# A change to a kernel

A Trainium2 kernel in raw Bass. Each change is traced through the code before it is run; then its result is given, and at the end why.

## The inputs

From the reference program:

~~~python
D_MODEL = 1024
BATCH = 1
SEQ = 256
DEPTH = 1
N_HEADS = 16
HEAD_DIM = 64
ATTN_WIDTH = N_HEADS * HEAD_DIM
MOBA_BLOCK = 256
MOBA_TOPK = 3
Q_CHUNK = 16
SSD_EXPAND = 2
D_INNER = SSD_EXPAND * D_MODEL
SSD_HEAD_DIM = 64
SSD_HEADS = D_INNER // SSD_HEAD_DIM
N_GROUPS = 4
HEADS_PER_GROUP = SSD_HEADS // N_GROUPS
D_STATE = 128
CONV_K = 4
SSD_CHUNK = 128
D_XBC = D_INNER + 2 * N_GROUPS * D_STATE
N_BRANCHES = 2
COL_Q = ATTN_WIDTH
COL_K = 2 * ATTN_WIDTH
COL_V = 3 * ATTN_WIDTH
COL_Z = COL_V + D_INNER
COL_XBC = COL_Z + D_XBC
COL_DT = COL_XBC + SSD_HEADS
N_IN = COL_DT + N_BRANCHES * D_MODEL
N_EXPERTS = 32
TOP_K = 4
D_FF = D_MODEL
SWIGLU_LIMIT = 7.0
SWIGLU_ALPHA = 1.702
MOE_BLOCK = 256
NORM_EPS = 1e-6
NEG_INF = -1e30
kernel_name = 'hybrid_moba_ssd_gated_moe'
_drawn_inputs = setup_inputs
def setup_inputs(seed: int = 0) -> dict:
    key = jax.random.key(seed)
    ks = jax.random.split(key, 24)
    def nrm(k, shape, scale):
        return jax.random.normal(k, shape, jnp.float32) * scale
    dt0 = jnp.exp(jax.random.uniform(ks[8], (DEPTH, SSD_HEADS), jnp.float32,
                                     minval=math.log(1e-3), maxval=math.log(1e-1)))
    return {
        'x': nrm(ks[0], (BATCH, SEQ, D_MODEL), 1.0),
        'ln1_w': 1.0 + nrm(ks[1], (DEPTH, D_MODEL), 0.01),
        'w_in': nrm(ks[2], (DEPTH, D_MODEL, N_IN), D_MODEL ** -0.5),
        'gate_b': nrm(ks[3], (DEPTH, N_BRANCHES, D_MODEL), 0.01),
        'q_norm_w': 1.0 + nrm(ks[4], (DEPTH, HEAD_DIM), 0.01),
        'k_norm_w': 1.0 + nrm(ks[5], (DEPTH, HEAD_DIM), 0.01),
        'conv_w': nrm(ks[6], (DEPTH, CONV_K, D_XBC), CONV_K ** -0.5),
        'conv_b': nrm(ks[7], (DEPTH, D_XBC), 0.01),
        'dt_bias': dt0 + jnp.log(-jnp.expm1(-dt0)),
        'a_log': jnp.log(jax.random.uniform(ks[9], (DEPTH, SSD_HEADS), jnp.float32, minval=1.0, maxval=16.0)),
        'd_skip': 1.0 + nrm(ks[10], (DEPTH, SSD_HEADS), 0.01),
        'ssd_norm_w': 1.0 + nrm(ks[11], (DEPTH, D_INNER), 0.01),
        'w_o_attn': nrm(ks[12], (DEPTH, ATTN_WIDTH, D_MODEL), ATTN_WIDTH ** -0.5),
        'w_o_ssd': nrm(ks[13], (DEPTH, D_INNER, D_MODEL), D_INNER ** -0.5),
        'w_out': nrm(ks[14], (DEPTH, D_MODEL, D_MODEL), D_MODEL ** -0.5),
        'ln2_w': 1.0 + nrm(ks[15], (DEPTH, D_MODEL), 0.01),
        'w_router': nrm(ks[16], (DEPTH, D_MODEL, N_EXPERTS), D_MODEL ** -0.5),
        'b_router': nrm(ks[17], (DEPTH, N_EXPERTS), 0.01),
        'w_gate_up': nrm(ks[18], (DEPTH, N_EXPERTS, D_MODEL, 2 * D_FF), D_MODEL ** -0.5),
        'b_gate_up': nrm(ks[19], (DEPTH, N_EXPERTS, 2 * D_FF), 0.01),
        'w_down': nrm(ks[20], (DEPTH, N_EXPERTS, D_FF, D_MODEL), D_FF ** -0.5),
        'b_down': nrm(ks[21], (DEPTH, N_EXPERTS, D_MODEL), 0.01),
    }
def setup_inputs(seed=0):
    import zlib
    import numpy as np
    out = dict(_drawn_inputs(seed))
    spreads = {}
    factors = {'gate_b': 7.106,
     'q_norm_w': 6.051,
     'k_norm_w': 3.749,
     'd_skip': 2.798,
     'ssd_norm_w': 2.691,
     'b_gate_up': 8.0,
     'b_down': 8.0}
    for name, (base, spread) in spreads.items():
        noise = np.random.default_rng([zlib.crc32(name.encode()), seed]).standard_normal(out[name].shape)
        drawn = base * np.exp(spread * noise) if base else spread * noise
        out[name] = jnp.asarray(drawn.astype(out[name].dtype))
    for name, factor in factors.items():
        out[name] = (out[name] * factor).astype(out[name].dtype)
    return out
~~~

## The kernel

This version passes the check below. Parts that the changes do not touch are left out, as marked.

~~~python
from contextlib import ExitStack
import concourse.bass as bass
from concourse import mybir
F32 = mybir.dt.float32
F32R = mybir.dt.float32r
I32 = mybir.dt.int32
U32 = mybir.dt.uint32
ALU = mybir.AluOpType
ACT = mybir.ActivationFunctionType
AX = mybir.AxisListType
P = 128
T = 256
NT = T // P
D = 1024
KD = D // P
HEADS, HD = 16, 64
INNER = 2048
SH, SP_ = 32, 64
G, HG = 4, 8
NC_ = 2
EXPERTS, TOPK = 32, 4
FF = 1024
EPS = 1e-6
COL_V, COL_Z, COL_XBC, COL_DT, COL_G = 2048, 3072, 5120, 8192, 8224
ROWS = 64
OVER = T * TOPK // ROWS
TABLE = EXPERTS + OVER + 1
# ... lines 28 to 33 stand in the diff
PRODUCTS = (
    [("q", 0), ("q", 1), ("k", 0), ("k", 1), ("v", 0), ("v", 1)]
    + [("ga", 0), ("ga", 1), ("gs", 0), ("gs", 1)]
    + [("xbc", j) for j in range(6)]
    + [("woa", 0), ("woa", 1)]
    + [("z", g) for g in range(G)]
    + [("wos", 0), ("wos", 1), ("wout", 0), ("wout", 1)]
)
INDEX = {pr: n for n, pr in enumerate(PRODUCTS)}
SLABS_OF = [4 if kind == "wos" else 2 for kind, _ in PRODUCTS]
# ... lines 44 to 49 stand in the diff
    TURNS[name] = len(TURN_SPLIT)
    TURN_SPLIT.extend([split] * count)
_turns("h", 4, True)
for _j in range(2):
    _turns(("q", _j), 2, False)
for _j in range(2):
    _turns(("k", _j), 2, False)
# ... lines 57 to 65 left out
XS, BT, CT, BTOK, CBM, EE, XDT, XDEC, XSD = 0, 4096, 5120, 6144, 6656, 7680, 9728, 10240, 10752
# ... lines 67 to 69 left out
HALF, SUM, GM, UC, SIG, T1, ACTV = 3072, 3584, 4096, 4352, 4608, 4864, 5120
ROUTE, BRAW, BDOWN = 5376, 7168, 9216
OVT = 5376
WORK = 11264
def decoder_layer(nc, x, ln1_w, w_in, gate_b, q_norm_w, k_norm_w, conv_w, conv_b, dt_bias, a_log,
                  d_skip, ssd_norm_w, w_o_attn, w_o_ssd, w_out, ln2_w, w_router, b_router,
                  w_gate_up, b_gate_up, w_down, b_down, out):
    x_d = x[0].rearrange("(t p) d -> p t d", p=P)
    out_d = out[0].rearrange("(t p) d -> p t d", p=P)
    def slab_source(n, s):
        kind, j = PRODUCTS[n]
        w, col = {
            "q": (w_in, N * j), "k": (w_in, 1024 + N * j), "v": (w_in, COL_V + N * j),
            "ga": (w_in, COL_G + N * j), "gs": (w_in, COL_G + D + N * j),
            "xbc": (w_in, COL_XBC + N * j), "z": (w_in, COL_Z + N * j),
            "woa": (w_o_attn, N * j), "wos": (w_o_ssd, N * j), "wout": (w_out, N * j),
# ... lines 86 to 93 stand in the diff
            return ctx.enter_context(nc.sbuf_tensor(name, shape, dt))
        def sem(name):
            return ctx.enter_context(nc.semaphore(name))
        raw = sb("raw", [P, RAW, 4, N])
        w_hi = sb("w_hi", [P, RING, 4, N], F32R)
        w_lo = sb("w_lo", [P, RING, 4, N], F32R)
        part_a = sb("part_a", [P, 2, 2048], F32R)
        part_b = sb("part_b", [P, 8192], F32R)
        work = sb("work", [P, WORK])
# ... lines 103 to 120 left out
        pu = ctx.enter_context(nc.psum_tensor("pu", [P, 4, N], F32))
        pt = ctx.enter_context(nc.psum_tensor("pt", [P, 2, N], F32))
        pa = ctx.enter_context(nc.psum_tensor("pa", [P, N], F32))
        pb = ctx.enter_context(nc.psum_tensor("pb", [P, N], F32))
        raw_in = [sem(f"raw_in{i}") for i in range(RAW)]
# ... lines 126 to 134 left out
        hi_ready = sem("hi_ready")
        lo_ready = sem("lo_ready")
        slab_used = sem("slab_used")
# ... lines 138 to 211 left out
        bsel_ready = sem("bsel_ready")
        gather_out = sem("gather_out")
        gather_read = sem("gather_read")
        ptab_out = sem("ptab_out")
        ptab_ready = sem("ptab_ready")
        grow_ready = sem("grow_ready")
        unit_out = sem("unit_out")
        unit_read = sem("unit_read")
        half_ready = sem("half_ready")
        gm_ready = sem("gm_ready")
        sig_ready = sem("sig_ready")
# ... lines 223 to 227 left out
        d_hi = sem("d_hi")
# ... lines 229 to 233 left out
        def w(at, n, *shape):
            v = work[:, at:at + n]
# ... lines 236 to 250 left out
        pt_all = pt[:, :, :].rearrange("p a n -> p (a n)")
        xeT = part_b[:, 0:1024].rearrange("p (k r) -> p k r", k=KD)
        actT = part_b[:, 1024:2048].rearrange("p (k r) -> p k r", k=KD)
        d_parts = [part_b[:, 2048 + 1024 * i:3072 + 1024 * i] for i in range(2)]
        b_gu = part_b[0:64, 4096:6144]
        p_rt = part_b[:, 6144:6400]
        p_tr = part_b[:, 6400:6656].rearrange("p (t r) -> p t r", t=NT)
        b_sel = part_b[0:64, 6656:6784]
# ... lines 259 to 271 left out
        def _(sp):
            sp.dma_start(resid[:, :, :], x_d).then_inc(x_in, 16)
            g = 0
            for n in range(len(PRODUCTS)):
                for s in range(SLABS_OF[n]):
                    if g >= RAW:
                        sp.wait_ge(lo_ready, g - RAW + 1)
                    sp.dma_start(raw[:, g % RAW, :, :], slab_source(n, s)).then_inc(raw_in[g % RAW], 16)
# ... lines 280 to 286 stand in the diff
            sp.wait_ge(tables, 2)
            n_over = sp.value_load(over_i[0:1, 0:1], min_val=0, max_val=OVER)
            with sp.If(n_over > 0):
                sp.wait_ge(over_tables, 1)
                with sp.Fori(EXPERTS, n_over + EXPERTS) as i:
                    e = sp.value_load(over_i[0:1, bass.ds(i - (EXPERTS - 1), 1)], min_val=0, max_val=EXPERTS - 1)
                    expert(i, e)
            sp.wait_ge(final, 2)
            sp.dma_start(out_d, mixed[:, :, :]).then_inc(out_done, 16)
            sp.wait_ge(out_done, 16)
        @block.gpsimd
        def _(pool):
# ... lines 299 to 301 left out
            for j, src in enumerate((dt_bias, a_log, d_skip)):
                pool.dma_start(head_row[:, j, :], src.partition_broadcast(P).rearrange("p a d -> p (a d)")).then_inc(params_in, 16)
            for j, src in enumerate((q_norm_w, k_norm_w)):
# ... lines 305 to 307 left out
            def link(ins):
                step[0] += 1
                ins.then_inc(pool_step, 1)
                pool.wait_ge(pool_step, step[0])
# ... lines 312 to 325 left out
            link(pool.iota(iota_i[:, :], pattern=[[0, 2], [1, ROWS]], base=0, channel_multiplier=0))
# ... lines 327 to 344 left out
            for n in range(NC_ * G):
# ... lines 346 to 357 left out
                else:
                    pool.nop().then_inc(xdt_ready, 1)
# ... lines 360 to 369 left out
            for i in range(2):
                pool.dma_start(work[32 * i:32 * i + 32, BRAW:BRAW + 2048], b_gate_up[0]).then_inc(bias_in, 16)
            pool.dma_start(work[0:32, BDOWN:BDOWN + 1024], b_down[0]).then_inc(bias_in, 16)
            pool.dma_start(w(LN2, D), ln2_w.partition_broadcast(P).rearrange("p a d -> p (a d)")).then_inc(ln_in, 16)
        @block.tensor
        def _(pe):
            def split_products(dst, stat_parts, move_parts, first, last):
                passes = [(0, 0), (0, 1), (1, 0)]
                for q, (a, b) in enumerate(passes):
                    last_mm = pe.matmul(dst, stat_parts[a], move_parts[b], start=first and q == 0, stop=last and q == 2)
                return last_mm
            def product(n):
# ... lines 382 to 390 left out
                for s in range(SLABS_OF[n]):
                    g = FIRST_SLAB[n] + s
                    pe.wait_ge(lo_ready, g + 1)
                    for t in range(4 if kind == "xbc" else NT):
                        for kk in range(4):
                            k = 4 * s + kk
                            if kind == "xbc":
                                dst = pu[:, base + t // 2, T * (t % 2):T * (t % 2 + 1)]
                                cols = slice(P * t, P * (t + 1))
                                for q, (a, b) in enumerate([(0, 0), (0, 1), (1, 0)]):
                                    mm = pe.matmul(dst, (w_hi, w_lo)[a][:, g % RING, kk, cols], hT[b][:, k, :],
                                                   start=k == 0 and q == 0 and t % 2 == 0, stop=k == k_tiles - 1 and q == 2,
                                                   skip_group_check=t % 2 == 1)
                            else:
                                mm = split_products(pu[:, base + t, :], [m[:, k, P * t:P * (t + 1)] for m in moving],
                                                    [w_hi[:, g % RING, kk, :], w_lo[:, g % RING, kk, :]],
                                                    k == 0, k == k_tiles - 1)
                    mm.then_inc(slab_used, 1)
                pe.wait_ge(slab_used, FIRST_SLAB[n] + SLABS_OF[n])
                pe.nop().then_inc(prod_out, 1)
            def turn(n, blocks):
# ... lines 412 to 415 left out
                for q, b in enumerate(blocks):
                    mm = pe.transpose(pt[:, n % 2, P * q:P * (q + 1)], b, ident[:, :])
                mm.then_inc(turn_out, 1)
            def turns_of_tokens(first, src, count):
                for r in range(count):
                    turn(first + r, [src(t, 2 * r + m) for m in range(2) for t in range(NT)])
# ... lines 422 to 429 left out
            for t in range(NT):
                for k in range(KD):
                    for q in range(4):
                        mm = pe.matmul(pb[:, SH * t:SH * (t + 1)], hT[q // 2][:, k, P * t:P * (t + 1)],
                                       (small_hi, small_lo)[q % 2][:, k, :], start=k == 0 and q == 0, stop=k == KD - 1 and q == 3)
            mm.then_inc(dt_out, 1)
# ... lines 436 to 445 left out
            pe.matmul(pb[:, 320:352], ones[:, :], dtb[:, 8, 0:SH], start=True, stop=True).then_inc(cs_out, 1)
# ... lines 447 to 453 left out
            def scores(hd):
# ... lines 455 to 460 left out
                rows = slice(HD * r, HD * (r + 1))
                pe.matmul(pt[:, hd % 2, 0:P], qT[rows, m, 0:P], kT[rows, m, 0:P], start=True, stop=True)
                pe.matmul(pt[:, hd % 2, P:3 * P], qT[rows, m, P:T], kT[rows, m, :], start=True, stop=True).then_inc(scores_out, 1)
            def turn_probs(hd):
# ... lines 465 to 468 left out
                for q in range(3):
                    mm = pe.transpose(pa[:, P * q:P * (q + 1)], pr[:, P * (0, 1, 2)[q]:P * (q + 1)], ident[:, :])
                mm.then_inc(probs_turned, 1)
            def values(hd):
# ... lines 473 to 479 left out
                rows = slice(HD * r, HD * (r + 1))
                cols = slice(HD * hd, HD * (hd + 1))
                pe.matmul(pb[rows, 0:P], v_sb[:, 0, cols], p_t[:, 0:P], start=True, stop=True)
                pe.matmul(pb[rows, P:T], v_sb[:, 0, cols], p_t[:, P:2 * P], start=True, stop=False)
                pe.matmul(pb[rows, P:T], v_sb[:, 1, cols], p_t[:, 2 * P:3 * P], start=False, stop=True).then_inc(pv_out, 1)
# ... lines 485 to 493 left out
            def xbc_turns(j):
                first = TURNS[("xbc", j)]
                if j == 0:
                    pe.wait_ge(scores_read, HEADS)
                for r in range(2):
                    for m in range(2):
                        pe.wait_ge(silu_done, 4 * j + 2 * r + m + 1)
                    n = first + r
                    if n >= 2:
                        pe.wait_ge(turn_hi, n - 1)
                    for m in range(2):
                        for t in range(NT):
                            mm = pe.transpose(pt[:, n % 2, T * t + P * m:T * t + P * (m + 1)],
                                              w(SILU + T * m, T)[:, P * t:P * (t + 1)], ident[:, :])
                    mm.then_inc(turn_out, 1)
# ... lines 509 to 516 left out
            for n in range(NC_ * G):
                c, g = divmod(n, G)
                mm = pe.matmul(pt_all[:, P * n:P * (n + 1)], bT[:, g, P * c:P * (c + 1)], cT[:, g, P * c:P * (c + 1)],
                               start=True, stop=True)
            mm.then_inc(cb_out, 1)
            def sums(n):
# ... lines 523 to 527 left out
                for hh in range(HG):
                    a = dtb[:, 8, SH * c + HG * g + hh:SH * c + HG * g + hh + 1].broadcast_to([P, P])
                    mm = pe.matmul(pt_all[:, P * hh:P * (hh + 1)], a, upper[:, :], start=True, stop=True)
                mm.then_inc(csb_out, 1)
            sums(0)
            for n in range(NC_ * G):
# ... lines 534 to 541 left out
                for hh in range(HG):
                    mm = pe.matmul(pa[:, SP_ * hh:SP_ * (hh + 1)], m_b[:, hh, :], w(XDT, N)[:, SP_ * hh:SP_ * (hh + 1)],
                                   start=True, stop=True)
                if c == 0:
                    mm.then_inc(y_out, 1)
                    if g >= 1:
                        pe.wait_ge(state_ready, g)
                    pe.matmul(pb[:, :], b_tok[:, g, :], w(XDEC, N), start=True, stop=True).then_inc(state_out, 1)
                else:
                    pe.wait_ge(state_ready, G)
                    pe.matmul(pb[:, :], cT[:, g, P:T], state[:, g, :], start=True, stop=True).then_inc(y_out, 1)
# ... lines 553 to 578 left out
            for t in range(NT):
                for k in range(KD):
                    for q in range(4):
                        mm = pe.matmul(pb[:, EXPERTS * t:EXPERTS * (t + 1)], oT[q // 2][:, k, P * t:P * (t + 1)],
                                       (small_hi, small_lo)[q % 2][:, k, :], start=k == 0 and q == 0, stop=k == KD - 1 and q == 3)
            mm.then_inc(logits_out, 1)
# ... lines 585 to 587 left out
            pe.matmul(pb[:, 64:96], strict, m_sel[:, 0, :], start=True, stop=True)
            pe.matmul(pb[:, 96:128], strict, m_sel[:, 1, :], start=True, stop=False)
            pe.matmul(pb[:, 96:128], ones[:, :], m_sel[:, 0, :], start=False, stop=True)
            for t in range(NT):
                pe.matmul(pb[:, 128:160], ones[:, :], m_sel[:, t, :], start=t == 0, stop=t == NT - 1)
            for t in range(NT):
                mm = pe.transpose(pa[0:EXPERTS, P * t:P * (t + 1)], gate[:, t, 0:EXPERTS], ident[:, :])
            mm.then_inc(rank_out, 1)
            pe.wait_ge(weights_tc, 1)
            pe.wait_ge(bias_in, 48)
            for t in range(NT):
                for hf in range(2):
                    mm = pe.matmul(pu[:, 2 * t + hf, :], w(ROUTE + 640, T)[0:EXPERTS, P * t:P * (t + 1)],
                                   w(BDOWN, D)[0:EXPERTS, N * hf:N * (hf + 1)], start=True, stop=True)
            mm.then_inc(acc_open, 1)
            def gather(half, before):
                before()
                for kk in range(4):
                    k = 4 * half + kk
                    for part in range(2):
                        for t in range(NT):
                            mm = pe.matmul(pb[:, P * kk + ROWS * part:P * kk + ROWS * (part + 1)],
                                           h2s[part][:, t, P * k:P * (k + 1)], p_tr[:, t, 0:ROWS],
                                           start=t == 0, stop=t == NT - 1)
# ... lines 612 to 618 stand in the diff
                            mm = pe.matmul(pu[:, 2 * t + hf, :], p_rt[:, P * t:P * (t + 1)],
                                           d_parts[part][:, N * hf:N * (hf + 1)], start=False, stop=True,
# ... lines 621 to 651 stand in the diff
                    pe.nop().then_inc(turn_start, 1)
                    act = work[0:ROWS, ACTV:ACTV + 256]
                    for m in range(2):
                        mm = pe.transpose(pa[:, ROWS * (2 * j + m):ROWS * (2 * j + m + 1)], act[:, P * m:P * (m + 1)],
                                          ident[0:ROWS, 0:ROWS])
                    mm.then_inc(at_out, 1)
                gate_up(0)
                combine(i)
                for t in range(NT):
                    pe.transpose(pb[:, P * t:P * (t + 1)], p_tr[:, t, :].bitcast(F32), ident[:, :])
                for t in range(NT):
                    mm = pe.matmul(pb[0:ROWS, T:T + 1], p_tr[:, t, 0:ROWS].bitcast(F32), gate[:, t, bass.ds(i, 1)],
                                   start=t == 0, stop=t == NT - 1)
                mm.then_inc(ptab_out, 1)
                for v in range(1, 4):
                    gate_up(v)
                    turn_act(v - 1)
                def before_a():
                    pe.wait_ge(p_ready, i + (2 + shift))
                    pe.wait_ge(ptab_ready, i + 1)
                    pe.wait_ge(grow_ready, i + 1)
# ... lines 673 to 690 stand in the diff
                tile(i, 0)
            n_over = pe.value_load(over_i[0:1, 0:1], min_val=0, max_val=OVER)
            with pe.If(n_over > 0):
                gather(0, lambda: (pe.wait_ge(p_ready, EXPERTS + 2), pe.wait_ge(gather_read, 2 * EXPERTS + 2)))
                gather(1, lambda: pe.wait_ge(gather_read, 2 * EXPERTS + 3))
                with pe.Fori(EXPERTS, n_over + EXPERTS) as i:
                    tile(i, 1)
            combine(n_over + EXPERTS)
        @block.scalar
        def _(act):
            step = [0]
            def link(ins):
                step[0] += 1
                ins.then_inc(act_step, 1)
                act.wait_ge(act_step, step[0])
            def hi(g):
                act.wait_ge(raw_in[g % RAW], 16 * (g // RAW + 1))
                if g >= RING:
                    act.wait_ge(slab_used, g - RING + 1)
                act.activation(w_hi[:, g % RING, :, :], raw[:, g % RAW, :, :], ACT.Copy).then_inc(hi_ready, 1)
# ... lines 711 to 713 left out
            def turned(n, dst, shape=None):
                act.wait_ge(turn_out, n + 1)
                src = pt[:, n % 2, :]
                act.activation(dst, src.rearrange("p (a b) -> p a b", a=shape) if shape else src, ACT.Copy).then_inc(turn_hi, 1)
            def norm(at, src, out_stat, done_before):
# ... lines 719 to 722 left out
                act.activation(stat[:, out_stat + 2:out_stat + 4], stat[:, out_stat:out_stat + 2], ACT.Sqrt,
                               bias=eps[:, 0:1], scale=1.0 / D).then_inc(root, 1)
# ... lines 725 to 731 left out
            act.activation(small_hi[:, :, :], w_small[:, :, :], ACT.Copy).then_inc(small_split_hi, 1)
            def qk(n):
# ... lines 734 to 741 left out
                act.activation(stat[:, 32:48], stat[:, 0:16], ACT.Sqrt, bias=eps[:, 0:1], scale=1.0 / HD).then_inc(root, 1)
# ... lines 743 to 754 left out
            act.activation(conv_col[:, :], pa[:, 0:120], ACT.Copy).then_inc(conv_cols, 1)
# ... lines 756 to 762 left out
            for j in range(2):
# ... lines 764 to 767 left out
                act.activation(v_sb[:, :, N * j:N * (j + 1)], pu[:, base:base + 2, :], ACT.Copy).then_inc(read_act, 1)
                act.wait_ge(read_act, j + 1)
                act.nop().then_inc(v_ready, 1)
                if j == 0:
                    qk_turned(3)
            def exps(hd):
# ... lines 774 to 776 left out
                act.activation(pr[:, 0:P], pr[:, 0:P], ACT.Exp, bias=stat[:, st:st + 1], scale=SCALE,
                               accum_out=stat[:, st + 2:st + 3]).then_inc(exp_done, 1)
                act.activation(pr[:, P:3 * P], pr[:, P:3 * P], ACT.Exp, bias=stat[:, st + 1:st + 2], scale=SCALE,
                               accum_out=stat[:, st + 3:st + 4]).then_inc(exp_done, 1)
            def probs_back(hd):
# ... lines 782 to 784 left out
                act.activation(w(PT + 3 * P * (hd % 2), 3 * P), pa[:, 0:3 * P], ACT.Copy).then_inc(pt_ready, 1)
            def o_part(hd):
                if hd % 2 == 1:
                    m = hd // 2
                    act.wait_ge(pv_out, hd + 1)
                    act.activation(oT[0][:, m, :], pb[:, 0:T], ACT.Copy).then_inc(o_hi, 1)
            def gates(n):
# ... lines 792 to 795 left out
                act.activation(v, v, ACT.Sigmoid).then_inc(gate_ready, 1)
# ... lines 797 to 808 left out
            def silus(j):
                for m in range(4):
                    u = 4 * j + m
                    act.wait_ge(conv_done, u + 1)
                    src = w(CONV + T * (u % 2), T)
                    if j < 4:
                        if u >= 2:
                            act.wait_ge(turn_out, TURNS[("xbc", 0)] + u // 2)
                        dst = w(SILU + T * (u % 2), T)
# ... lines 818 to 834 left out
            for n in range(NC_ * G):
                decay(n)
                if 1 <= n <= G:
                    act.wait_ge(state_out, n)
                    act.activation(state[:, n - 1, :], pb[:, :], ACT.Copy).then_inc(state_ready, 1)
                if n == 1 or n == 4:
                    split(INDEX[("woa", n // 4)] + 1)
            for g in range(G):
                n = INDEX[("z", g)]
                split(n + 1, range(RING) if g == G - 1 else None)
# ... lines 845 to 848 left out
                act.nop().then_inc(silu_z, 1)
# ... lines 850 to 854 left out
                act.activation(stat[:, 8 + 2 * g:10 + 2 * g], stat[:, 2 * g:2 * g + 2], ACT.Sqrt,
                               bias=eps[:, 0:1], scale=1.0 / N).then_inc(gated_root, 1)
                for r in range(2):
                    turned(TURNS[("z", g)] + r, yT[0][:, 4 * g + 2 * r:4 * g + 2 * r + 2, :], 2)
            split(INDEX[("wos", 0)], [RING])
# ... lines 860 to 867 left out
            act.activation(small_hi[:, :, :], w_small[:, :, :], ACT.Copy).then_inc(small_split_hi, 1)
            act.wait_ge(bias_in, 48)
            act.activation(b_gu, work[0:64, BRAW:BRAW + 2048], ACT.Copy).then_inc(bias_hi, 1)
            act.wait_ge(x2_ready, 2)
            norm(N2SQ, resid, 16, 6)
            for t in range(NT):
                act.wait_ge(h2_ready, t + 1)
                act.activation(h2s[0][:, t, :], w(H2, 2048, NT)[:, t, :], ACT.Copy).then_inc(h2_hi, 1)
# ... lines 876 to 879 left out
            act.activation(ex, ex, ACT.Exp).then_inc(route_exp, 1)
            act.wait_ge(rank_out, 1)
            act.activation(w(ROUTE + 640, T)[0:EXPERTS, :], pa[0:EXPERTS, 0:T], ACT.Copy).then_inc(weights_tc, 1)
            def gathered(half, count):
                act.wait_ge(gather_out, count)
                act.activation(xeT[:, 4 * half:4 * half + 4, :], pb[:, :].rearrange("p (k r) -> p k r", k=4),
# ... lines 886 to 924 stand in the diff
                tile(i, 0)
            n_over = act.value_load(over_i[0:1, 0:1], min_val=0, max_val=OVER)
            with act.If(n_over > 0):
                gathered(0, 2 * EXPERTS + 3)
                gathered(1, 2 * EXPERTS + 4)
# ... lines 930 to 935 stand in the diff
            def link(ins):
                step[0] += 1
                ins.then_inc(dve_step, 1)
                dve.wait_ge(dve_step, step[0])
            def lo(g):
                dve.wait_ge(hi_ready, g + 1)
                dve.tensor_tensor(w_lo[:, g % RING, :, :], raw[:, g % RAW, :, :], w_hi[:, g % RING, :, :],
                                  ALU.subtract).then_inc(lo_ready, 1)
# ... lines 944 to 946 left out
            def turned_lo(n, dst, hi_part):
                dve.wait_ge(turn_hi, n + 1)
                dve.tensor_tensor(dst, pt[:, n % 2, :].rearrange("p (a b) -> p a b", a=2), hi_part, ALU.subtract).then_inc(turn_lo, 1)
# ... lines 950 to 961 left out
            dve.tensor_tensor(small_lo[:, :, :], w_small[:, :, :], small_hi[:, :, :], ALU.subtract).then_inc(small_split, 1)
            dve.wait_ge(params_in, 16 * 7)
            link(dve.tensor_tensor(qk_row[:, 1, :], qk_row[:, 0, :], qk_row[:, 1, :], ALU.mult))
            def qk(n):
# ... lines 966 to 977 left out
                if kind == "q":
                    dve.tensor_tensor(qn, src, r, ALU.mult).then_inc(read_dve, 1)
                    dve.wait_ge(read_dve, n + 1)
                    dve.nop().then_inc(qk_ready, 1)
# ... lines 982 to 989 left out
            link(dve.tensor_tensor(dtb[:, 0, :].rearrange("p (t h) -> p t h", t=NT), pb[:, 0:64].rearrange("p (t h) -> p t h", t=NT), b2, ALU.add))
# ... lines 991 to 1008 left out
            link(dve.tensor_copy(dtb[:, 5, :], pb[:, 256:320]))
            dve.tensor_tensor(dtb[:, 6, 0:SH], pb[:, 320:352], dtb[:, 5, 0:SH], ALU.subtract).then_inc(decay_ready, 1)
# ... lines 1011 to 1016 left out
            def masked(hd):
# ... lines 1018 to 1022 left out
                dve.tensor_tensor(pr, pt[:, hd % 2, 0:3 * P], mask[:, :], ALU.add).then_inc(scores_read, 1)
# ... lines 1024 to 1034 left out
            def o_part(hd):
                if hd % 2 == 1:
                    m = hd // 2
                    dve.wait_ge(o_hi, m + 1)
                    dve.tensor_tensor(oT[1][:, m, :], pb[:, 0:T], oT[0][:, m, :], ALU.subtract).then_inc(o_lo, 1)
            def gates(n):
# ... lines 1041 to 1049 left out
                dve.nop().then_inc(row_used, 1)
                dve.nop().then_inc(gate_sum, 1)
# ... lines 1052 to 1063 left out
            def convolve(j):
# ... lines 1065 to 1069 left out
                for m in range(4):
                    u = 4 * j + m
                    src = pu[:, 2 * (n % 2) + m // 2, T * (m % 2):T * (m % 2 + 1)]
# ... lines 1073 to 1085 left out
                dve.nop().then_inc(read_dve, 1)
# ... lines 1087 to 1092 left out
            def decay(n):
# ... lines 1094 to 1100 left out
                dve.tensor_tensor(e, pt_all.rearrange("p (h l) -> p h l", l=P), cs, ALU.subtract).then_inc(csb_read, 1)
                dve.wait_ge(csb_read, n + 1)
                dve.tensor_scalar(e, e, 0.0, None, ALU.min).then_inc(decay_arg, 1)
            def y_sum(n):
# ... lines 1105 to 1108 left out
                if c == 1:
                    ec = dtb[:, 10, HG * g:HG * (g + 1)].rearrange("p (h a) -> p h a", a=1).broadcast_to([P, HG, SP_])
                    tmp = w(XDEC, N, HG)
                    link(dve.tensor_tensor(tmp, pb[:, :].rearrange("p (h q) -> p h q", h=HG), ec, ALU.mult))
# ... lines 1113 to 1136 left out
            for g in range(G):
                n = INDEX[("z", g)]
                split(n + 1, range(RING) if g == G - 1 else None)
# ... lines 1140 to 1152 left out
                dve.nop().then_inc(row_used, 1)
                for q in range(2):
                    kk = slice(4 * g + 2 * q, 4 * g + 2 * q + 2)
                    turned_lo(TURNS[("z", g)] + q, yT[1][:, kk, :], yT[0][:, kk, :])
# ... lines 1157 to 1165 left out
            split(INDEX[("wos", 0)], [RING])
# ... lines 1167 to 1174 left out
            dve.tensor_tensor(small_lo[:, :, :], w_small[:, :, :], small_hi[:, :, :], ALU.subtract).then_inc(small_split, 1)
            dve.wait_ge(bias_hi, 1)
            dve.tensor_tensor(b_gu[32:64, :], work[32:64, BRAW:BRAW + 2048], b_gu[32:64, :], ALU.subtract).then_inc(bias_split, 1)
# ... lines 1178 to 1186 left out
            for t in range(NT):
                dve.wait_ge(h2_hi, t + 1)
                dve.tensor_tensor(h2s[1][:, t, :], w(H2, 2048, NT)[:, t, :], h2s[0][:, t, :], ALU.subtract).then_inc(h2_split, 1)
# ... lines 1190 to 1200 left out
            link(dve.tensor_tensor(logit, pb[:, 0:64].rearrange("p (t e) -> p t e", t=NT),
# ... lines 1202 to 1207 left out
            dve.tensor_tensor(ex, top[:, :, 0:TOPK], top[:, :, 0:1].broadcast_to([P, NT, TOPK]), ALU.subtract).then_inc(route_exp_arg, 1)
# ... lines 1209 to 1225 left out
            dve.tensor_tensor(w(ROUTE + 512, P), upper[:, :], ident[:, :], ALU.subtract).then_inc(chosen, 1)
            dve.wait_ge(rank_out, 1)
            rk = w(ROUTE + 64, 64, NT)
            link(dve.tensor_scalar(rk, pb[:, 64:128].rearrange("p (t e) -> p t e", t=NT), 1.0, None, ALU.add))
            link(dve.tensor_tensor(rk, rk, m_sel, ALU.mult))
            link(dve.tensor_scalar(slot[:, :, 0:EXPERTS], rk, -1.0, None, ALU.add))
            link(dve.tensor_copy(count[:, :], pb[:, 128:160]))
            dve.nop().then_inc(tables, 1)
            link(dve.tensor_scalar(rk[:, 0, :], count[:, :], ROWS + 0.5, None, ALU.is_gt))
            for q in (2, 3):
                link(dve.scalar_tensor_tensor(rk[:, 0, :], count[:, :], ROWS * q + 0.5, rk[:, 0, :], ALU.is_gt, ALU.add))
# ... lines 1237 to 1247 stand in the diff
                for t in range(NT):
                    ins = dve.tensor_scalar(p_tr[:, t, :], iota_r[:, :], slot[:, t, bass.ds(i, 1)], None, ALU.is_equal)
                ins.then_inc(p_ready, 1)
            def bias_select(i):
# ... lines 1252 to 1260 stand in the diff
                    s_ = work[0:ROWS, SUM:SUM + N]
                    dve.tensor_tensor(s_, pt[0:ROWS, v % 2, :], work[0:ROWS, HALF:HALF + N], ALU.add).then_inc(unit_read, 1)
                    dve.wait_ge(unit_read, i * 6 + (v + 7))
                    gu = s_.rearrange("p (f two) -> p f two", two=2)
                    dve.tensor_scalar(work[0:ROWS, GM:GM + 256], gu[:, :, 0], LIMIT, None, ALU.min).then_inc(gm_ready, 1)
                    dve.tensor_scalar(work[0:ROWS, UC:UC + 256], gu[:, :, 1], LIMIT, -LIMIT, ALU.min, ALU.max)
                def swiglu(v):
                    dve.wait_ge(sig_ready, i * 4 + (v + 1))
                    if v == 0:
                        dve.wait_ge(ptab_ready, i + 1)
                        dve.tensor_copy(g_row[:, :], pb[0:ROWS, T:T + 1]).then_inc(grow_ready, 1)
                        dve.wait_ge(grow_ready, i + 1)
                    if v >= 1:
                        dve.wait_ge(at_out, i * 4 + v)
                    dve.scalar_tensor_tensor(work[0:ROWS, T1:T1 + 256], work[0:ROWS, GM:GM + 256], g_row[:, 0:1],
                                             work[0:ROWS, SIG:SIG + 256], ALU.mult, ALU.mult).then_inc(over_step, 1)
                    dve.wait_ge(over_step, i * 4 + (v + 1))
                    dve.scalar_tensor_tensor(work[0:ROWS, ACTV:ACTV + 256], work[0:ROWS, UC:UC + 256], 1.0,
                                             work[0:ROWS, T1:T1 + 256], ALU.add, ALU.mult).then_inc(act_ready, 1)
                def at_lo_part(j):
# ... lines 1281 to 1307 stand in the diff
            n_over = dve.value_load(over_i[0:1, 0:1], min_val=0, max_val=OVER)
            with dve.If(n_over > 0):
                flags = w(OVT, 96)
                number = w(OVT + 96, 96)
                passes = w(OVT + 192, 96)
                which = w(OVT + 288, 96)
                slots = w(OVT + 384, 96)
                values_ = w(OVT + 480, 16)
                pick = work[:, OVT + 512:OVT + 512 + 16 * 96].rearrange("p (j m) -> p j m", j=OVER)
                prod = work[:, OVT + 2048:OVT + 2048 + 16 * 96].rearrange("p (j m) -> p j m", j=OVER)
                def along(a):
                    return a.rearrange("p (b m) -> p b m", b=1).broadcast_to([P, OVER, 96])
                for q in (1, 2, 3):
                    cut = slice(32 * (q - 1), 32 * q)
                    link(dve.tensor_scalar(flags[:, cut], count[:, :], ROWS * q + 0.5, None, ALU.is_gt))
                    link(dve.memset(passes[:, cut], float(ROWS * q)))
# ... lines 1324 to 1332 left out
                for t in range(NT):
                    for q in (1, 2, 3):
                        link(dve.tensor_scalar(slots[:, 32 * (q - 1):32 * q], slot[:, t, 0:EXPERTS], float(-ROWS * q), None, ALU.add))
# ... lines 1336 to 1339 left out
                    link(dve.tensor_tensor(prod, pick, along(slots), ALU.mult))
                    link(dve.tensor_reduce(gate[:, t, EXPERTS:EXPERTS + OVER], prod, AX.X, ALU.add))
                dve.nop().then_inc(over_tables, 1)
                dve.wait_ge(gather_out, 2 * EXPERTS + 2)
                one_hot(EXPERTS)
                bias_select(EXPERTS)
# ... lines 1346 to 1351 stand in the diff
                                  ALU.add).then_inc(final, 1)
_INS = ["x", "ln1_w", "w_in", "gate_b", "q_norm_w", "k_norm_w", "conv_w", "conv_b", "dt_bias", "a_log",
        "d_skip", "ssd_norm_w", "w_o_attn", "w_o_ssd", "w_out", "ln2_w", "w_router", "b_router",
        "w_gate_up", "b_gate_up", "w_down", "b_down"]
def kernel(**inputs):
    import numpy as _np
# ... lines 1358 to 1365 left out
    args.append(nc.dram_tensor("out_0", (1, T, D), F32, kind="ExternalOutput").ap())
# ... lines 1367 to 1369 left out
~~~

## The check

Each version is built for the chip and then run in the instruction-level simulator with its race detector on. The run must end, and the outputs must be finite and agree with the reference within bounds. A version can fail by a data race, a semaphore race, a deadlock, NaN or inf, wrong values, a read of memory that it has not written, or a refusal by the build. The simulator fills memory that was never written with NaN and refuses most reads of bytes that still belong to an earlier tile.

## Change 1, to the kernel above

~~~diff
--- before.py
+++ after.py
@@ -28,6 +28,8 @@
 N = 512
 RAW, RING = 4, 3
 SLABS = 12
+NATIVE = RAW - 1
+SPLIT_SLABS = SLABS * (RAW - 1) // RAW
 SCALE = HD ** -0.5
 MASKED = -1e30
 LIMIT, ALPHA = 7.0, 1.702
@@ -44,6 +46,8 @@
 FIRST_SLAB = [sum(SLABS_OF[:n]) for n in range(len(PRODUCTS))]
 MIXER_SLABS = sum(SLABS_OF)
 READ_BY_ACT = [kind in ("v", "z") for kind, _ in PRODUCTS]
+def splits_before(s):
+    return s // RAW * (RAW - 1) + s % RAW
 TURNS = {}
 TURN_SPLIT = []
 def _turns(name, count, split):
@@ -86,8 +90,8 @@
         }[kind]
         return w[0, 4 * P * s:4 * P * (s + 1), col:col + N].rearrange("(k p) n -> p k n", p=P)
     def expert_slab_source(e, s):
-        w, u = (w_gate_up, s // 2) if s < 8 else (w_down, s // 2 - 4)
-        rows = w[0, bass.ds(e, 1), 4 * P * (s % 2):4 * P * (s % 2 + 1), N * u:N * (u + 1)]
+        w, u, half = (w_gate_up, s // 2, s % 2) if s < 8 else (w_down, s % 2, s // 2 - 4)
+        rows = w[0, bass.ds(e, 1), 4 * P * half:4 * P * (half + 1), N * u:N * (u + 1)]
         return rows.rearrange("a (k p) n -> p (a k) n", p=P)
     with ExitStack() as ctx:
         def sb(name, shape, dt=F32):
@@ -280,7 +284,10 @@
                     g += 1
             def expert(i, e):
                 for s in range(SLABS):
-                    sp.wait_ge(lo_ready, i * SLABS + (MIXER_SLABS + s - RAW + 1))
+                    if s % RAW == NATIVE:
+                        sp.wait_ge(slab_used, i * SLABS + (MIXER_SLABS + s - RAW + 1))
+                    else:
+                        sp.wait_ge(lo_ready, i * SPLIT_SLABS + (MIXER_SLABS + splits_before(s - RAW) + 1))
                     sp.dma_start(raw[:, s % RAW, :, :], expert_slab_source(e, s)).then_inc(raw_in[s % RAW], 16)
             with sp.Fori(0, EXPERTS) as i:
                 expert(i, i)
@@ -612,7 +619,6 @@
                 mm.then_inc(gather_out, 1)
             def combine(i):
                 pe.wait_ge(unit_read, i * 6 + 6)
-                pe.wait_ge(d_hi, i * 2 + 2)
                 for t in range(NT):
                     for hf in range(2):
                         for part in range(2):
@@ -621,31 +627,31 @@
                                            skip_group_check=True)
                 mm.then_inc(combined, 1)
             def tile(i, shift):
-                def unit_slab(v, s, operand, first, last):
-                    g = 2 * v + s
-                    slot_ = (MIXER_SLABS + g) % RING
-                    pe.wait_ge(lo_ready, i * SLABS + (MIXER_SLABS + g + 1))
-                    for kk in range(4):
-                        for part, ring in enumerate((w_hi, w_lo)):
-                            mm = pe.matmul(pt[:, v % 2, :], operand[:, 4 * s + kk, :], ring[:, slot_, kk, :],
-                                           start=first and s == 0 and kk == 0 and part == 0,
-                                           stop=last and s == 1 and kk == 3 and part == 1)
+                def slab(s, bank, operand, first, last):
+                    half = s % 2 if s < 8 else s // 2 - 4
+                    if s % RAW == NATIVE:
+                        pe.wait_ge(raw_in[NATIVE], i * (16 * SLABS // RAW) + 16 * ((MIXER_SLABS + s) // RAW + 1))
+                        for kk in range(4):
+                            mm = pe.matmul(pt[:, bank, :], operand[:, 4 * half + kk, :].bitcast(F32), raw[:, NATIVE, kk, :],
+                                           start=first and kk == 0, stop=last and kk == 3)
+                    else:
+                        pe.wait_ge(lo_ready, i * SPLIT_SLABS + (MIXER_SLABS + splits_before(s) + 1))
+                        for kk in range(4):
+                            for part, ring in enumerate((w_hi, w_lo)):
+                                mm = pe.matmul(pt[:, bank, :], operand[:, 4 * half + kk, :], ring[:, s % RAW, kk, :],
+                                               start=first and kk == 0 and part == 0, stop=last and kk == 3 and part == 1)
                     mm.then_inc(slab_used, 1)
-                def done(v):
-                    pe.wait_ge(slab_used, i * SLABS + (MIXER_SLABS + 2 * v + 2))
-                    pe.nop().then_inc(unit_out, 1)
+                    if last:
+                        pe.wait_ge(slab_used, i * SLABS + (MIXER_SLABS + s + 1))
+                        pe.nop().then_inc(unit_out, 1)
                 def gate_up(v):
-                    if v < 2:
-                        pe.wait_ge(unit_read, i * 6 + 6)
-                    else:
-                        pe.wait_ge(unit_read, i * 6 + (v + 5))
                     if v == 0:
                         pe.wait_ge(bsel_ready, i + (1 + shift))
                         pe.wait_ge(gather_read, i * 2 + (2 + 2 * shift))
+                    pe.wait_ge(unit_read, i * 6 + (v + 5))
                     pe.matmul(pt[:, v % 2, :], b_sel, b_gu[:, N * v:N * (v + 1)], start=True, stop=False)
                     for s in range(2):
-                        unit_slab(v, s, xeT, False, True)
-                    done(v)
+                        slab(2 * v + s, v % 2, xeT, False, s == 1)
                 def turn_act(j):
                     pe.wait_ge(act_ready, i * 4 + (j + 1))
                     pe.wait_ge(at_lo, i * 4 + (j + 4))
@@ -673,18 +679,19 @@
                 gather(0, before_a)
                 pe.wait_ge(unit_read, i * 6 + 9)
                 pe.wait_ge(at_lo, i * 4 + 6)
-                unit_slab(4, 0, actT, True, True)
+                slab(8, 0, actT, True, False)
+                pe.wait_ge(unit_read, i * 6 + 10)
+                slab(9, 1, actT, True, False)
                 gather(1, lambda: pe.wait_ge(gather_read, i * 2 + (3 + 2 * shift)))
                 turn_act(3)
                 pe.wait_ge(at_lo, i * 4 + 8)
-                unit_slab(4, 1, actT, True, True)
-                done(4)
-                pe.wait_ge(unit_read, i * 6 + 10)
-                for s in range(2):
-                    unit_slab(5, s, actT, True, True)
-                done(5)
+                slab(10, 0, actT, False, True)
+                slab(11, 1, actT, False, True)
             pe.wait_ge(bias_split, 1)
             pe.wait_ge(tables, 3)
+            for bank in range(2):
+                mm = pe.matmul(pt[:, bank, :], b_sel, b_gu[:, 0:N], start=True, stop=True)
+            mm.then_inc(unit_out, 6)
             gather(0, lambda: pe.wait_ge(p_ready, 1))
             gather(1, lambda: pe.wait_ge(gather_read, 1))
             with pe.Fori(0, EXPERTS) as i:
@@ -886,39 +893,53 @@
                                ACT.Copy).then_inc(gather_read, 1)
             def tile(i, shift):
                 def hi_part(s):
-                    g = MIXER_SLABS + s
-                    act.wait_ge(raw_in[g % RAW], i * (16 * SLABS // RAW) + 16 * (g // RAW + 1))
-                    act.wait_ge(slab_used, i * SLABS + (g - RING + 1))
-                    act.activation(w_hi[:, g % RING, :, :], raw[:, g % RAW, :, :], ACT.Copy).then_inc(hi_ready, 1)
+                    act.wait_ge(raw_in[s % RAW], i * (16 * SLABS // RAW) + 16 * ((MIXER_SLABS + s) // RAW + 1))
+                    act.wait_ge(slab_used, i * SLABS + (MIXER_SLABS + s - RAW + 1))
+                    act.activation(w_hi[:, s % RAW, :, :], raw[:, s % RAW, :, :], ACT.Copy).then_inc(hi_ready, 1)
+                def half(v):
+                    act.wait_ge(unit_out, i * 6 + (v + 7))
+                    act.activation(work[0:ROWS, HALF:HALF + N], pt[ROWS:P, v % 2, :], ACT.Copy).then_inc(half_ready, 1)
+                def sigmoid(v):
+                    act.wait_ge(gm_ready, i * 4 + (v + 1))
+                    act.activation(work[0:ROWS, SIG:SIG + 256], work[0:ROWS, GM:GM + 256], ACT.Sigmoid,
+                                   scale=ALPHA).then_inc(sig_ready, 1)
+                def one_hot_turned():
+                    act.wait_ge(ptab_out, i + 1)
+                    act.activation(p_rt, pb[:, 0:T], ACT.Copy).then_inc(ptab_ready, 1)
                 def at_hi_part(j):
                     act.wait_ge(at_out, i * 4 + (j + 1))
                     act.activation(actT[:, 2 * j:2 * j + 2, 0:ROWS],
                                    pa[:, P * j:P * (j + 1)].rearrange("p (k r) -> p k r", k=2), ACT.Copy).then_inc(at_hi, 1)
-                for v in range(6):
-                    hi_part(2 * v)
-                    if v == 1:
-                        pass
-                    hi_part(2 * v + 1)
-                    if v < 4:
-                        act.wait_ge(unit_out, i * 6 + (v + 1))
-                        act.activation(work[0:ROWS, HALF:HALF + N], pt[ROWS:P, v % 2, :], ACT.Copy).then_inc(half_ready, 1)
-                        act.wait_ge(gm_ready, i * 4 + (v + 1))
-                        act.activation(work[0:ROWS, SIG:SIG + 256], work[0:ROWS, GM:GM + 256], ACT.Sigmoid,
-                                       scale=ALPHA).then_inc(sig_ready, 1)
-                        if v == 0:
-                            act.wait_ge(ptab_out, i + 1)
-                            act.activation(p_rt, pb[:, 0:T], ACT.Copy).then_inc(ptab_ready, 1)
-                        if v >= 1:
-                            at_hi_part(v - 1)
-                    if v == 3:
-                        gathered(0, i * 2 + (3 + 2 * shift))
-                    if v == 4:
-                        gathered(1, i * 2 + (4 + 2 * shift))
-                        at_hi_part(3)
-                    if v >= 4:
-                        act.wait_ge(unit_out, i * 6 + (v + 1))
-                        act.activation(d_parts[0][:, N * (v - 4):N * (v - 3)], pt[:, v % 2, :], ACT.Copy).then_inc(d_hi, 1)
-            act.nop().then_inc(d_hi, 2)
+                hi_part(0)
+                down_hi(i, 0)
+                hi_part(1)
+                down_hi(i, 1)
+                hi_part(2)
+                half(0)
+                one_hot_turned()
+                sigmoid(0)
+                hi_part(4)
+                at_hi_part(0)
+                hi_part(5)
+                half(1)
+                sigmoid(1)
+                hi_part(6)
+                at_hi_part(1)
+                half(2)
+                sigmoid(2)
+                hi_part(8)
+                at_hi_part(2)
+                gathered(0, i * 2 + (3 + 2 * shift))
+                hi_part(9)
+                half(3)
+                sigmoid(3)
+                hi_part(10)
+                gathered(1, i * 2 + (4 + 2 * shift))
+                at_hi_part(3)
+            def down_hi(i, u):
+                act.wait_ge(unit_out, i * 6 + (u + 5))
+                act.activation(d_parts[0][:, N * u:N * (u + 1)], pt[:, u, :], ACT.Copy).then_inc(d_hi, 1)
+            act.wait_ge(slab_used, MIXER_SLABS)
             gathered(0, 1)
             gathered(1, 2)
             with act.Fori(0, EXPERTS) as i:
@@ -930,6 +951,8 @@
                 with act.Fori(EXPERTS, n_over + EXPERTS) as i:
                     tile(i, 1)
                 act.nop()
+            for u in range(2):
+                down_hi(n_over + EXPERTS, u)
         @block.vector
         def _(dve):
             step = [0]
@@ -1237,11 +1260,9 @@
             link(dve.tensor_reduce(over[:, 0:1], rk[:, 0, :], AX.X, ALU.add))
             link(dve.tensor_copy(over_i[0:1, 0:1], over[0:1, 0:1]))
             dve.nop().then_inc(tables, 1)
-            for q in range(2):
-                link(dve.memset(d_parts[q].bitcast(F32), 0.0))
             link(dve.memset(p_rt.bitcast(F32), 0.0))
             link(dve.memset(b_sel.bitcast(F32), 0.0))
-            dve.nop().then_inc(unit_read, 6)
+            dve.nop().then_inc(unit_read, 4)
             dve.nop().then_inc(at_lo, 4)
             dve.nop().then_inc(tables, 1)
             def one_hot(i):
@@ -1252,9 +1273,8 @@
                 dve.tensor_scalar(b_sel[:, 0:ROWS], ones[0:64, 0:ROWS], esel[:, bass.ds(i, 1)], None, ALU.mult).then_inc(bsel_ready, 1)
             def tile(i, shift):
                 def lo_part(s):
-                    g = MIXER_SLABS + s
-                    dve.wait_ge(hi_ready, i * SLABS + (g + 1))
-                    dve.tensor_tensor(w_lo[:, g % RING, :, :], raw[:, g % RAW, :, :], w_hi[:, g % RING, :, :],
+                    dve.wait_ge(hi_ready, i * SPLIT_SLABS + (MIXER_SLABS + splits_before(s) + 1))
+                    dve.tensor_tensor(w_lo[:, s % RAW, :, :], raw[:, s % RAW, :, :], w_hi[:, s % RAW, :, :],
                                       ALU.subtract).then_inc(lo_ready, 1)
                 def clamp(v):
                     dve.wait_ge(half_ready, i * 4 + (v + 1))
@@ -1281,27 +1301,38 @@
                     dve.wait_ge(at_hi, i * 4 + (j + 1))
                     dve.tensor_tensor(actT[:, 2 * j:2 * j + 2, ROWS:P], pa[:, P * j:P * (j + 1)].rearrange("p (k r) -> p k r", k=2),
                                       actT[:, 2 * j:2 * j + 2, 0:ROWS], ALU.subtract).then_inc(at_lo, 1)
-                for v in range(6):
-                    lo_part(2 * v)
-                    lo_part(2 * v + 1)
-                    if v < 4:
-                        clamp(v)
-                        swiglu(v)
-                        if v >= 1:
-                            at_lo_part(v - 1)
-                    if v == 1:
-                        dve.wait_ge(ptab_out, i + 1)
-                        one_hot(i + 1)
-                    if v == 3:
-                        dve.wait_ge(unit_out, i * 6 + 4)
-                        bias_select(i + 1)
-                    if v == 4:
-                        at_lo_part(3)
-                    if v >= 4:
-                        dve.wait_ge(d_hi, i * 2 + (v - 1))
-                        dve.tensor_tensor(d_parts[1][:, N * (v - 4):N * (v - 3)], pt[:, v % 2, :],
-                                          d_parts[0][:, N * (v - 4):N * (v - 3)], ALU.subtract).then_inc(unit_read, 1)
+                lo_part(0)
+                down_lo(i, 0)
+                lo_part(1)
+                down_lo(i, 1)
+                lo_part(2)
+                clamp(0)
+                swiglu(0)
+                lo_part(4)
+                dve.wait_ge(ptab_out, i + 1)
+                one_hot(i + 1)
+                at_lo_part(0)
+                lo_part(5)
+                clamp(1)
+                swiglu(1)
+                lo_part(6)
+                at_lo_part(1)
+                clamp(2)
+                swiglu(2)
+                lo_part(8)
+                at_lo_part(2)
+                lo_part(9)
+                clamp(3)
+                swiglu(3)
+                bias_select(i + 1)
+                lo_part(10)
+                at_lo_part(3)
+            def down_lo(i, u):
+                dve.wait_ge(d_hi, i * 2 + (u + 1))
+                dve.tensor_tensor(d_parts[1][:, N * u:N * (u + 1)], pt[:, u, :], d_parts[0][:, N * u:N * (u + 1)],
+                                  ALU.subtract).then_inc(unit_read, 1)
             one_hot(0)
+            dve.wait_ge(unit_out, 6)
             bias_select(0)
             with dve.Fori(0, EXPERTS) as i:
                 tile(i, 0)
@@ -1346,6 +1377,8 @@
                 with dve.Fori(EXPERTS, n_over + EXPERTS) as i:
                     tile(i, 1)
                 dve.nop()
+            for u in range(2):
+                down_lo(n_over + EXPERTS, u)
             dve.wait_ge(combined, n_over + (EXPERTS + 1))
             for t in range(NT):
                 dve.tensor_tensor(mixed[:, t, :], resid[:, t, :], pu[:, 2 * t:2 * t + 2, :].rearrange("p a n -> p (a n)"),
~~~

### Trace

Step 1, the hunks.
- Constants: `NATIVE` = 3, `SPLIT_SLABS` = 9; helper `splits_before`.
- `expert_slab_source`: down slabs reordered (u = s % 2).
- SP `expert`: raw slots refilled on `lo_ready` or, for slot 3, on `slab_used`.
- PE `combine`: `d_hi` wait dropped.
- PE `tile`: `slab`, with a native fp32 path from `raw`; new `unit_read` waits.
- PE down part: slabs 8 to 11 alternate `pt` banks 0, 1, 0, 1. A prologue writes both banks and adds 6 to `unit_out`.
- ACT: reordered stream; the down copies of tile i-1 move into tile i; a `slab_used` wait; an epilogue.
- DVE: `d_parts` memsets gone, `unit_read` seed 6 to 4, reordered stream, `unit_out` wait before `bias_select(0)`, epilogue.

Step 2, constants. `SLABS_OF` has 26 products, 24 with 2 and two `wos` with 4, so `MIXER_SLABS` = 56. 56 % 4 = 0, so slot (56+s) % 4 equals s % 4. Split slabs 0,1,2,4,5,6,8,9,10 have `splits_before` 0 to 8, which is nine. ACT and DVE list exactly those nine in their tiles. `w_hi[:, s % RAW]` reaches at most slot 2, inside RING = 3.

Step 3, raw refills. Tile i, s=0 waits `lo_ready` >= 9i + 56 - 3 + 1 = 9i+54. For i >= 1 the previous tile's slab 8 is its seventh split: 56 + 9(i-1) + 7 = 9i+54, exact. For i=0, slab 52 needs 53 and 54 is stronger. s=4 waits 9i+57, slab 0, exact. Slot 3: s=3 waits `slab_used` >= 12i+56 (all earlier slabs used), s=7 waits 12i+60 (slab 3), s=11 waits 12i+64 (slab 7). At i=0 the mixer's ACT and DVE readers of slot 3 are covered, because PE waited on `lo_ready` before using slab 55.

Step 4, native arrival. PE waits `raw_in[3]` >= 48i + 16*((56+s)//4+1). For s=3, i=0 this is 240; slab 59 is the fifteenth load of slot 3 and 16*15 = 240. Slabs 7 and 11 give 256 and 272, and tile 1 begins at 288. Can two loads fill one count? The next load of the slot waits for `slab_used` of the reader, so only one is in flight.

Step 5, ring slots. `hi_part(s)` waits `slab_used` >= 12i+53+s. s=0 gives 56+12(i-1)+9, meaning slab 8 of the previous tile, the last user of ring slot 0. In tile 0 the mixer ring is g % 3: slab 54 sits in slot 0, 55 in slot 1, 53 in slot 2, so 53 alone would be too early. The added `act.wait_ge(slab_used, MIXER_SLABS)` precedes everything and closes it. `lo_part` follows `hi_ready`, so `w_lo` inherits that.

Step 6, native operand. `operand[:, 4 * half + kk, :].bitcast(F32)` is [128,128]; `raw[:, 3, kk, :]` is [128,512] fp32; the output is one bank. The kernel already runs fp32 products of that width (`b_tok`, `w(XDEC, N)`). Slabs 3, 7 and 11 have `first` False, so no start flag clears the bank. The product gives xe_hi·w in rows 0:64 and xe_lo·w in 64:128, which `clamp` sums. Values are at least as precise as before.

Step 7, down slab mapping. s=8: u0, half 0; 9: u1, half 0; 10: u0, half 1; 11: u1, half 1. PE computes `half = s // 2 - 4` the same way, with bank = u. Halves 0 use `actT` blocks 0..3, gated by `at_lo` 4i+6 (seed 4 plus parts 0 and 1). Halves 1 wait 4i+8. The two open groups lie in different banks. The Trainium skill's PSUM page makes a zero region one 2 KiB bank, so the start of slab 9 does not clear bank 0.

Step 8, first trip of the delayed down copies. `down_hi(0,u)` waits `unit_out` 5 and 6; the prologue gives 6. PE waits `bias_split` and `tables` 3 first; `b_sel` was memset to zero with a link before that, and `b_gu` rows 0:64 were written by ACT, with rows 32:64 overwritten by DVE. Zero times finite data puts 0 in all 128 rows of both banks. So `d_parts` are fully written with zeros before `combine(0)` and their removed memsets are not missed; the `p_rt` memset remains. `bias_select(0)` waits `unit_out` 6, so it does not overwrite `b_sel` under the prologue. Earlier `pt` readers: the router matmuls use `oT` lo parts from the last turns; the exact waits are in left-out lines, though that product needs those reads finished.

Step 9, `unit_out` and `unit_read` counts. `unit_out` before tile i is 6+6i; `half(v)` waits 6i+v+7, exact. The previous tile's slabs 10 and 11 give 6i+5 and 6i+6, matching `down_hi`. `unit_read` starts at 4; `down_lo` takes it to 6i+5 and 6i+6, clamps to 6i+7..10. `gate_up(0)` waits 6i+5 (bank 0 read), `gate_up(1)` 6i+6, `gate_up(2)` 6i+7, `gate_up(3)` 6i+8, slab 8 6i+9 (clamp 2), slab 9 6i+10 (clamp 3). `clamp`'s own wait, 6i+v+7, agrees. `half` precedes `clamp` through `half_ready`, so no ACT and DVE read of one bank overlaps.

Step 10, `combine` without `d_hi`. It waits `unit_read` 6i+6, given by `down_lo(i,1)`, which waited for `d_hi` 2i+2; both parts are written. Is `d_parts` overwritten under an older `combine`? `down_hi(i)` needs `unit_out` 6i+5, raised after later PE matmuls have completed; the TensorE page says matmuls complete in program order. `p_rt` of tile i-1 is replaced only after `ptab_out` i+1, behind `combine(i)`.

Step 11, deadlock, middle tile. ACT hi0, down 0, hi1, down 1, hi2 need only the previous tile. DVE lo0..lo2 and both downs follow. PE runs slabs 0, 1, combine, `ptab_out`. `half(0)`, `one_hot_turned`, clamp 0, `sigmoid(0)`, swiglu 0 follow. hi4 needs slab 0; PE slabs 2 and 3 need no later ACT work, then `turn_act(0)` frees `at_hi_part(0)`. lo5 comes after `at_lo_part(0)`, which needs only that turn. hi6 needs slab 2; slab 7 needs slab 3 used; hi8 needs slab 4. `gathered(0)` needs gather 0, which PE reaches after `turn_act(2)` on swiglu 2, already passed. hi9, half 3 and clamp 3 free slab 9; hi10 needs slab 6; then gather 1, `turn_act(3)`, lo10, `at_lo_part(3)`, slabs 10 and 11. No cycle.

Step 12, removed wait before `bias_select(i+1)`. It now follows clamp 3, which followed `half(3)` and `unit_out` 6i+10, so all four reads of `b_sel` are done. `one_hot(i+1)` keeps its `ptab_out` wait. `HALF`, `SIG` and `ACTV` reuse remain ordered by `gm_ready`, in-order clamps and `at_out`.

Step 13, last trip. With n = n_over + 32, the epilogue waits `unit_out` 6n+5 and 6n+6 (total 6n+6), raises `d_hi` to 2n+2 and `unit_read` to 6n+6, and `combine(n)` runs. The overflow branch between touches `pb`, `xeT`, `p_tr` and `b_sel`, never `pt`. The `combined` total of n+1 matches DVE's final wait.

Step 14, forecast. No fault was found. The riskiest new access is PE reading `raw[:, NATIVE, kk, :]` directly; it is closed by the `raw_in[NATIVE]` wait before and SP's `slab_used` wait after. A remaining doubt is the increment of 6 on a matmul, whose form appears elsewhere only on `nop`, and the left-out lines around the last turns. The version is expected to pass.

Verdict before the run: it passes the check (chance of passing: 87 in 100).

### Result

The version passed the check.

## Why change 1 passed

A near version failed with a data race:

~~~text
RaceCondition: Single-core race (core 0)
WRITE(part_b) without proper synchronization with prior op READ(part_b) which is PE instruction #2196, but this WRITE is only synchronized with PE instructions through #2190.
Prior Instruction I-3056 :  PE Matmult out=[dt.float32@pt_set+512:[[1024, 128], [1, 512]]] in=[dt.float32r@part_b_set+4096:[[8192, 64], [1, 512]], dt.float32r@part_b_set+6656:[[8192, 64], [1, 128]]] start_tensor_calc=True stop_tensor_calc=True tile_size=(64, 128) tile_position=(0, 0)  update:S[unit_out]+=6
[cut]
~~~

From that version to this one:

~~~diff
--- before.py
+++ after.py
@@ -1333,4 +1333,5 @@
                                   ALU.subtract).then_inc(unit_read, 1)
             one_hot(0)
+            dve.wait_ge(unit_out, 6)
             bias_select(0)
             with dve.Fori(0, EXPERTS) as i:
~~~

The place most easily broken is the new prologue on PE. Both `pe.matmul(pt[:, bank, :], b_sel, b_gu[:, 0:N], ...)` read `b_sel`, and `bias_select(0)` on DVE then rewrites `b_sel[:, 0:ROWS]`. In the old kernel no PE instruction read `b_sel` before the wait on `bsel_ready`, so that write needed no wait. DVE's `tables` increment only releases PE; it tells DVE nothing about PE's reads.

`dve.wait_ge(unit_out, 6)` closes this. Only the second matmul raises `unit_out`, and the Trainium skill's TensorE page has matmuls complete in program order, so the first is done too.

The near version lacks only that line. Its message names the reader: output `pt_set+512`, inputs `part_b_set+4096` (`b_gu`) and `part_b_set+6656` (`b_sel`), `unit_out` += 6. That is PE #2196, while the write was synchronized only through #2190. The writer is cut off; it is likely `bias_select(0)`, since `one_hot(0)` writes columns 6400 to 6655.

The rule, from the code and the message: a write on one engine must be ordered after the other engine's last read, as here by a wait on a semaphore that this read raises. The prologue's zeros also replace the removed `d_parts` memsets, through the first `down_hi` and `down_lo`.

On a chip. No chip run of this version is shown, and a pass in the simulator leaves that open.

The trace in hindsight. The forecast was right. Step 8 decided it: it found the prologue's read of `b_sel` and the `unit_out` 6 wait.

Step 13 is false in "never `pt`": the overflow branch runs `tile(i, 1)`, whose `slab` and `gate_up` write `pt`; the counts it gives, 6n+6 and n+1, still hold.

Step 14 is false in "appears elsewhere only on `nop`": DMAs carry `then_inc(..., 16)`. The pass settles that doubt, as the matmul's increment of 6 built and ran.

Step 8 left the earlier readers of `pt` to left-out lines; the pass shows no race there in the simulator. Step 6's claim about `b_tok` also rests on a definition not printed.

To carry over. When a change adds an early read of a buffer on one engine, check the next write of that buffer on another engine for a wait that covers the last such read.
